# A change to a kernel

A Trainium2 kernel in Tile for eight cores. Each change is traced through the code before it is run; then its result is given, and at the end why.

## The reference

~~~python
import jax, jax.numpy as jnp
from jax import lax
import numpy as np
D_MODEL = 2048
BATCH = 1
SEQ = 256
DEPTH = 1
POOL_WIDTH = D_MODEL // 2
POOL_WINDOWS = (2, 4, 8, 16)
N_POOL_GROUPS = len(POOL_WINDOWS)
POOL_GROUP = POOL_WIDTH // N_POOL_GROUPS
HEAD_DIM = 64
N_Q_HEADS = (D_MODEL - POOL_WIDTH) // HEAD_DIM
N_KV_HEADS = max(N_Q_HEADS // 4, 1)
Q_PER_KV = N_Q_HEADS // N_KV_HEADS
ATTN_WIDTH = N_Q_HEADS * HEAD_DIM
KV_WIDTH = N_KV_HEADS * HEAD_DIM
MIX_WIDTH = POOL_WIDTH + ATTN_WIDTH
IN_WIDTH = POOL_WIDTH + ATTN_WIDTH + 2 * KV_WIDTH
WINDOW = 128
BLOCK = 128
D_FF = (D_MODEL * 11) // 4
CONV_WIDTH = 3
EPS = 1e-6
NEG_INF = -1e30
kernel_name = "hybrid_pool_swa_alibi_convffn_encoder"
def rms_norm(x, g):
    xf = x.astype(jnp.float32)
    y = xf * lax.rsqrt(jnp.mean(xf * xf, axis=-1, keepdims=True) + EPS)
    return (y * g.astype(jnp.float32)).astype(x.dtype)
def alibi_slopes():
    i = np.arange(1, N_Q_HEADS + 1, dtype=np.float32)
    return jnp.asarray(np.power(2.0, -8.0 * i / N_Q_HEADS).astype(np.float32))
def pool_mixer(u, w_pool, pool_scale):
    b, s, _ = u.shape
    uf = u.astype(jnp.float32).reshape(b, s, N_POOL_GROUPS, POOL_GROUP)
    csum = jnp.pad(jnp.cumsum(uf, axis=1), ((0, 0), (1, 0), (0, 0), (0, 0)))
    t = jnp.arange(s)
    means = []
    for g, w in enumerate(POOL_WINDOWS):
        lo = jnp.clip(t - w // 2, 0, s)
        hi = jnp.clip(t + w // 2, 0, s)
        cnt = (hi - lo).astype(jnp.float32)
        c_g = csum[:, :, g]
        win = jnp.take(c_g, hi, axis=1) - jnp.take(c_g, lo, axis=1)
        means.append(win / cnt[None, :, None])
    mean = jnp.stack(means, axis=2)
    d = (mean - uf).astype(u.dtype)
    y = jnp.einsum('bsgc,gcd->bsgd', d, w_pool)
    return y.reshape(b, s, POOL_WIDTH) * pool_scale
def windowed_gqa(q, k, v, sink):
    b, s = q.shape[0], q.shape[1]
    nb = s // BLOCK
    qb = q.reshape(b, nb, BLOCK, N_KV_HEADS, Q_PER_KV, HEAD_DIM)
    qb = jnp.moveaxis(qb, 1, 0)
    pad = ((0, 0), (BLOCK, BLOCK), (0, 0), (0, 0))
    kp = jnp.pad(k, pad)
    vp = jnp.pad(v, pad)
    slopes = alibi_slopes().reshape(N_KV_HEADS, Q_PER_KV)
    sink_l = sink.astype(jnp.float32).reshape(N_KV_HEADS, Q_PER_KV)
    scale = HEAD_DIM ** -0.5
    def one_block(args):
        i, q_i = args
        k_i = lax.dynamic_slice_in_dim(kp, i * BLOCK, 3 * BLOCK, axis=1)
        v_i = lax.dynamic_slice_in_dim(vp, i * BLOCK, 3 * BLOCK, axis=1)
        qpos = i * BLOCK + jnp.arange(BLOCK)
        kpos = i * BLOCK - BLOCK + jnp.arange(3 * BLOCK)
        dist = jnp.abs(qpos[:, None] - kpos[None, :])
        valid = (dist <= WINDOW) & (kpos >= 0)[None, :] & (kpos < s)[None, :]
        logits = jnp.einsum('bqhgd,bkhd->bhgqk', q_i, k_i,
                            preferred_element_type=jnp.float32) * scale
        logits = logits - slopes[None, :, :, None, None] * dist.astype(jnp.float32)
        logits = jnp.where(valid, logits, NEG_INF)
        sink_col = jnp.broadcast_to(sink_l[None, :, :, None, None], logits.shape[:-1] + (1,))
        probs = jax.nn.softmax(jnp.concatenate([logits, sink_col], axis=-1), axis=-1)[..., :-1]
        out = jnp.einsum('bhgqk,bkhd->bqhgd', probs.astype(v.dtype), v_i)
        return out.reshape(b, BLOCK, ATTN_WIDTH)
    outs = lax.map(one_block, (jnp.arange(nb), qb))
    return jnp.moveaxis(outs, 0, 1).reshape(b, s, ATTN_WIDTH)
def conv_ffn(h, w_gate, w_up, conv_w, conv_b, w_down):
    gate = h @ w_gate
    up = h @ w_up
    gp = jnp.pad(gate, ((0, 0), (1, 1), (0, 0)))
    gate = gp[:, :-2] * conv_w[0] + gp[:, 1:-1] * conv_w[1] + gp[:, 2:] * conv_w[2] + conv_b
    return (jax.nn.gelu(gate, approximate=True) * up) @ w_down
def setup_float32(seed: int = 0) -> dict:
    key = jax.random.key(0)
    ks = jax.random.split(key, 16)
    f32 = jnp.float32
    L = DEPTH
    def nrm(k, shape, scale):
        return jax.random.normal(k, shape, f32) * scale
    return {
        "x": jax.random.normal(ks[0], (BATCH, SEQ, D_MODEL), f32),
        "norm_pre_mix": 1.0 + nrm(ks[1], (L, D_MODEL), 0.05),
        "w_in": nrm(ks[2], (L, D_MODEL, IN_WIDTH), D_MODEL ** -0.5),
        "w_pool": nrm(ks[3], (L, N_POOL_GROUPS, POOL_GROUP, POOL_GROUP), POOL_GROUP ** -0.5),
        "pool_scale": 1.0 + nrm(ks[4], (L, POOL_WIDTH), 0.1),
        "attn_sink": nrm(ks[5], (L, N_Q_HEADS), 0.5),
        "w_out": nrm(ks[6], (L, MIX_WIDTH, D_MODEL), MIX_WIDTH ** -0.5),
        "norm_post_mix": 1.0 + nrm(ks[7], (L, D_MODEL), 0.05),
        "norm_pre_ffn": 1.0 + nrm(ks[8], (L, D_MODEL), 0.05),
        "w_gate": nrm(ks[9], (L, D_MODEL, D_FF), D_MODEL ** -0.5),
        "w_up": nrm(ks[10], (L, D_MODEL, D_FF), D_MODEL ** -0.5),
        "conv_w": nrm(ks[11], (L, CONV_WIDTH, D_FF), CONV_WIDTH ** -0.5),
        "conv_b": nrm(ks[12], (L, D_FF), 0.01),
        "w_down": nrm(ks[13], (L, D_FF, D_MODEL), D_FF ** -0.5),
        "norm_post_ffn": 1.0 + nrm(ks[14], (L, D_MODEL), 0.05),
    }
def reference_float32(x, norm_pre_mix, w_in, w_pool, pool_scale, attn_sink, w_out, norm_post_mix,
              norm_pre_ffn, w_gate, w_up, conv_w, conv_b, w_down, norm_post_ffn):
    b, s, _ = x.shape
    for l in range(DEPTH):
        h = rms_norm(x, norm_pre_mix[l])
        p = h @ w_in[l]
        o0 = POOL_WIDTH
        o1 = o0 + ATTN_WIDTH
        o2 = o1 + KV_WIDTH
        u_pool = p[..., :o0]
        q = p[..., o0:o1].reshape(b, s, N_Q_HEADS, HEAD_DIM)
        k = p[..., o1:o2].reshape(b, s, N_KV_HEADS, HEAD_DIM)
        v = p[..., o2:].reshape(b, s, N_KV_HEADS, HEAD_DIM)
        y_pool = pool_mixer(u_pool, w_pool[l], pool_scale[l])
        y_attn = windowed_gqa(q, k, v, attn_sink[l])
        mix = jnp.concatenate([y_pool, y_attn], axis=-1) @ w_out[l]
        x = x + rms_norm(mix, norm_post_mix[l])
        f = rms_norm(x, norm_pre_ffn[l])
        y = conv_ffn(f, w_gate[l], w_up[l], conv_w[l], conv_b[l], w_down[l])
        x = x + rms_norm(y, norm_post_ffn[l])
    return x
_drawn_inputs = setup_float32
def setup_float32(seed=0):
    import zlib
    import numpy as np
    out = dict(_drawn_inputs(seed))
    spreads = {}
    factors = {'attn_sink': 6.867, 'conv_b': 8.0}
    for name, (base, spread) in spreads.items():
        noise = np.random.default_rng([zlib.crc32(name.encode()), seed]).standard_normal(out[name].shape)
        drawn = base * np.exp(spread * noise) if base else spread * noise
        out[name] = __import__('jax').numpy.asarray(drawn.astype(out[name].dtype))
    for name, factor in factors.items():
        out[name] = (out[name] * factor).astype(out[name].dtype)
    return out
def setup_inputs():
    return {k: jnp.asarray(v).astype(jnp.bfloat16) for k, v in setup_float32(0).items()}
def reference(**inputs):
    out = reference_float32(**{k: v.astype(jnp.float32) for k, v in inputs.items()})
    return jax.tree.map(lambda v: v.astype(jnp.bfloat16), out)
~~~

## The kernel

This version passes the check below.

~~~python
import numpy as np
import ml_dtypes
import concourse.bass as bass
import concourse.tile as tile
from concourse import mybir
from contextlib import ExitStack
BF = mybir.dt.bfloat16
F32 = mybir.dt.float32
I32 = mybir.dt.int32
ACTF = mybir.ActivationFunctionType
ALU = mybir.AluOpType
AX = mybir.AxisListType
CORES = [list(range(8))]
D = 2048
EPS = 1e-6
SHARD = ("core_a", "core_b", "hbm")
def input_shard_spec():
    return {
        "w_out": (None, None, SHARD),
        "w_gate": (None, None, SHARD),
        "w_up": (None, None, SHARD),
        "w_down": (None, None, SHARD),
        "conv_w": (None, None, SHARD),
        "conv_b": (None, SHARD),
    }
def _tables():
    cnt = np.zeros((8, 256), np.float32)
    per_core = np.zeros((8, 3), np.float32)
    t = np.arange(256)
    for c in range(8):
        w = (2, 4, 8, 16)[c // 2]
        cnt[c] = np.minimum(t + w // 2, 256) - np.maximum(t - w // 2, 0)
        for h in range(2):
            per_core[c, h] = np.power(np.float32(2.0), np.float32(-8.0) * np.float32(2 * c + h + 1) / 16)
        per_core[c, 2] = ((w - 1) / 2) ** 2
    return cnt, per_core
def kernel(tc, ins, outs):
    nc = tc.nc
    bf = ml_dtypes.bfloat16
    out = outs[0][0]
    x = ins["x"][0]
    w_in = ins["w_in"][0].rearrange("(k p) f -> p k f", p=128)
    w_pool = ins["w_pool"][0]
    w_out = ins["w_out"][0].rearrange("(k p) f -> p k f", p=128)
    w_gate = ins["w_gate"][0].rearrange("(k p) f -> p k f", p=128)
    w_up = ins["w_up"][0].rearrange("(k p) f -> p k f", p=128)
    w_down = ins["w_down"][0].rearrange("(r f) n -> f r n", f=704)
    cnt, per_core = _tables()
    rcnt = np.float32(1.0) / cnt
    rhi = rcnt.astype(bf)
    t_rcnt = nc.inline_tensor(np.stack([rhi, (rcnt - rhi.astype(np.float32)).astype(bf)], axis=1), "c_rcnt")
    ncnt_t = -cnt.reshape(8, 2, 128).transpose(0, 2, 1)
    t_core = nc.inline_tensor(np.ascontiguousarray(np.concatenate([np.repeat(per_core[:, None, :], 128, axis=1), ncnt_t], axis=2)), "c_core")
    pid = nc.partition_id()
    kvh = pid // 2
    V, S, P, T, G = nc.vector, nc.scalar, nc.sync, nc.tensor, nc.gpsimd
    SYNC = mybir.DependencyInfo(mybir.DependencyClass.Sync, mybir.DependencyReason.DATA)
    with ExitStack() as st:
        sb = st.enter_context(tc.tile_pool(name="sb", bufs=1))
        wk = st.enter_context(tc.tile_pool(name="wk", bufs=2))
        ps = st.enter_context(tc.tile_pool(name="ps", bufs=8, space=bass.MemoryType.PSUM))
        pm_cm = tc.tile_pool(name="pm", bufs=1, side="right")
        pm = pm_cm.__enter__()
        pa_cm = tc.tile_pool(name="pa", bufs=1)
        pa = pa_cm.__enter__()
        def bank(dt=F32):
            return ps.tile([128, 512 if dt == F32 else 1024], dt, tag="bank", name="bank")
        tick = sb.tile([1, 8], F32, name="tick")
        def behind(d, inst):
            tc.add_manual_dep(d.ins, inst.ins.name, SYNC, reason="behind the exchange")
        e1a = sb.tile([128, 8, 256], BF, name="e1a")
        e1b = sb.tile([128, 8, 256], BF, name="e1b")
        e2 = [sb.tile([128, 8, 256], BF, name=f"e2_{m}") for m in range(2)]
        e2s = [sb.tile([128, 8, 1], F32, name=f"e2s{t}") for t in range(2)]
        e2t = sb.tile([128, 8, 4], F32, name="e2t")
        e3 = [sb.tile([128, 8, 256], BF, name=f"e3_{j}") for j in range(5)] + [sb.tile([128, 4, 256], BF, name="e3_5")]
        ey = [sb.tile([128, 8, 256], BF, name=f"ey{t}") for t in range(2)]
        es = [sb.tile([128, 8, 2], F32, name=f"es{t}") for t in range(2)]
        cc = st.enter_context(tc.collective(
            replica_groups=CORES, sems=17,
            shared_outs=[t[:] for t in [e1a, e1b, *e2, *e2s, e2t, *e3, *ey, *es]]))
        sems = list(cc.sems)
        st.enter_context(tc.manual_schedule())
        def bcast(dstt, src, view=None, pat="R p f -> S p R f"):
            s = sems.pop(0)
            inc = cc.remote_dma_broadcast_einops(dstt[:] if view is None else view, src, remote_sem=s, repeat=pat)
            cc.wait_inc(s, inc, acquire=[dstt[:]])
            return G.memset(tick[:], 0.0)
        idb = sb.tile([128, 128], BF, name="idb")
        g0r = pa.tile([16, 128], BF, name="g0r")
        S.dma_start(out=g0r[:], in_=ins["norm_pre_mix"][0].rearrange("(k p) -> k p", p=128))
        xn = pa.tile([128, 2, D], BF, name="xn")
        for h in range(2):
            for tt in range(2):
                P.dma_start(out=xn[:, tt, h * 1024:(h + 1) * 1024], in_=x[tt * 128:(tt + 1) * 128, h * 1024:(h + 1) * 1024])
        mhalf = sb.tile([128, 2], F32, name="mhalf")
        G.memset(mhalf[:], -0.5)
        invd = sb.tile([128, 8, 2], F32, name="invd")
        G.memset(invd[:], 1.0 / D)
        delta = pa.tile([128, 2, 256], F32, name="delta")
        G.iota(delta[:], pattern=[[-128, 2], [1, 256]], base=0, channel_multiplier=-1, allow_small_or_imprecise_dtypes=True)
        rcr = pa.tile([2, 256], BF, name="rcr")
        G.dma_start(out=rcr[:], in_=t_rcnt[bass.ds(pid, 1)].rearrange("o p a -> (o p) a"))
        slope = sb.tile([128, 5], F32, name="slope")
        G.dma_start(out=slope[:], in_=t_core[bass.ds(pid, 1)].rearrange("o p a -> (o p) a"))
        sinkb = sb.tile([128, 2], BF, name="sinkb")
        G.dma_start(out=sinkb[:], in_=ins["attn_sink"][0:1, bass.ds(pid * 2, 2)].broadcast_to([128, 2]))
        prow1 = sb.tile([28, 128], BF, name="prow1")
        G.dma_start(out=prow1[0:8, :], in_=ins["pool_scale"][0].rearrange("(k p) -> k p", p=128))
        G.dma_start(out=prow1[8:24, :], in_=ins["norm_pre_ffn"][0].rearrange("(k p) -> k p", p=128))
        G.dma_start(out=prow1[24:26, :], in_=ins["norm_post_mix"][0, bass.ds(pid * 256, 256)].rearrange("(k p) -> k p", p=128))
        G.dma_start(out=prow1[26:28, :], in_=ins["norm_pre_ffn"][0, bass.ds(pid * 256, 256)].rearrange("(k p) -> k p", p=128))
        prow = sb.tile([24, 128], BF, name="prow")
        G.memset(prow[:], 0.0)
        wq = pa.tile([128, 16, 128], BF, name="wq")
        wkk = pa.tile([128, 16, 64], BF, name="wkk")
        wvv = pa.tile([128, 16, 64], BF, name="wvv")
        wpp = pa.tile([128, 16, 128], BF, name="wpp")
        dst = pa.tile([128, 2, 256], BF, name="dst")
        bnd = pa.tile([128, 2, 256], BF, name="bnd")
        def load_in(t, off, n):
            for c in range(2):
                P.dma_start(out=t[:, 8 * c:8 * c + 8, :], in_=w_in[:, 8 * c:8 * c + 8, bass.ds(off, n)])
        load_in(wkk, kvh * 64 + 2048, 64)
        for c0, c1 in ((0, 8), (8, 12), (12, 16)):
            P.dma_start(out=wq[:, c0:c1, :], in_=w_in[:, c0:c1, bass.ds(pid * 128 + 1024, 128)])
        load_in(wvv, kvh * 64 + 2304, 64)
        load_in(wpp, pid * 128, 128)
        wpl = pm.tile([128, 8, 256], BF, name="wpl")
        P.dma_start(out=wpl[:], in_=w_pool.rearrange("g (c p) d -> p (g c) d", p=128))
        wo = pm.tile([128, 16, 256], BF, name="wo")
        P.dma_start(out=wo[:, 0:8, :], in_=w_out[:, 0:8, :])
        P.dma_start(out=wo[:, 8:16, :], in_=w_out[:, 8:16, :])
        g3b = sb.tile([128, 256], BF, name="g3b")
        wrm = sb.tile([128, 512], BF, name="wrm")
        V.memset(wrm[:], 0.0)
        onesf = sb.tile([128, 128], F32, name="onesf")
        V.memset(onesf[:], 1.0)
        onesb = sb.tile([128, 128], BF, name="onesb")
        V.memset(onesb[:], 1.0)
        far = pa.tile([128, 2, 256], F32, name="far")
        adl = pa.tile([128, 2, 256], F32, name="adl")
        d2 = pa.tile([128, 2, 256], F32, name="d2")
        V.tensor_scalar(out=idb[:], in0=delta[:, 0, 0:128], scalar1=0.0, scalar2=None, op0=ALU.is_equal)
        V.scalar_tensor_tensor(out=adl[:], in0=delta[:], scalar=-1.0, in1=delta[:], op0=ALU.mult, op1=ALU.max)
        V.tensor_scalar(out=far[:], in0=adl[:], scalar1=128.0, scalar2=1e33, op0=ALU.is_gt, op1=ALU.mult)
        V.tensor_tensor(out=dst[:], in0=adl[:], in1=far[:], op=ALU.add)
        def warm(n):
            b = bank()
            for _ in range(n):
                T.matmul(b[:], wrm[:, 0:128], wrm[:], start=True, stop=True)
        def rstd(dst_, src, n):
            t = wk.tile([128, 2], F32, name="rs")
            V.tensor_scalar(out=t[:, 0:n], in0=src, scalar1=1.0 / D, scalar2=EPS, op0=ALU.mult, op1=ALU.add)
            G.tensor_tensor(out=dst_, in0=t[:, 0:n], in1=mhalf[:, 0:n], op=ALU.pow)
        def expand(r, exact):
            n = 2 if exact else 1
            hl = wk.tile([128, 2, 2], F32, name="hl")
            hb = wk.tile([128, 2], BF, name="hb")
            if exact:
                V.tensor_copy(out=hb[:], in_=r)
                V.tensor_copy(out=hl[:, 0, :], in_=hb[:])
                V.tensor_tensor(out=hl[:, 1, :], in0=r, in1=hl[:, 0, :], op=ALU.subtract)
            dg = wk.tile([128, 2, 2, 128], BF, name="dg")
            for i in range(n):
                for tt in range(2):
                    V.tensor_scalar(out=dg[:, i, tt, :], in0=idb[:], scalar1=hl[:, i, tt:tt + 1] if exact else r[:, tt:tt + 1], scalar2=None, op0=ALU.mult)
            def spread():
                b = bank()
                for tt in range(2):
                    for i in range(n):
                        T.matmul(b[:, tt * 128:(tt + 1) * 128], onesb[:], dg[:, i, tt, :], start=i == 0, stop=i == n - 1)
                return b[:, 0:256]
            return spread
        warm(7)
        ssx = sb.tile([128, 2, 2], F32, name="ssx")
        pt = bank(BF)
        T.transpose(pt[:, 0:16], g0r[:], idb[0:16, 0:16])
        g0 = sb.tile([128, 16], F32, name="g0")
        for h in range(2):
            for tt in range(2):
                xp = xn[:, tt, h * 1024:(h + 1) * 1024]
                if (h, tt) == (0, 1):
                    junkv = pa.tile([128, 1024], BF, name="junkv")
                    V.tensor_tensor_reduce(out=junkv[:], in0=xp, in1=xp, scale=1.0, scalar=0.0, op0=ALU.mult, op1=ALU.add, accum_out=ssx[:, tt, h:h + 1])
                else:
                    junk = pa.tile([128, 1024], BF, name="junk")
                    S.activation(out=junk[:], in_=xp, func=ACTF.Square, accum_out=ssx[:, tt, h:h + 1])
                if (h, tt) == (0, 0):
                    S.copy(out=g0[:], in_=pt[:, 0:16])
        xT = sb.tile([128, 16, 256], BF, name="xT")
        xg = [pa.tile([128, 4, 256], BF, name=f"xg{q}") for q in range(4)]
        bx = []
        sx = sb.tile([128, 2], F32, name="sx")
        r0 = sb.tile([128, 2], F32, name="r0")
        for q in range(4):
            b = bank(BF).rearrange("p (k s) -> p k s", k=4)
            bx.append(b)
            for kk in range(4):
                for tt in range(2):
                    T.transpose(b[:, kk, tt * 128:(tt + 1) * 128], xn[:, tt, (4 * q + kk) * 128:(4 * q + kk + 1) * 128], idb[:])
            for kk in range(4):
                k = 4 * q + kk
                if q == 3:
                    S.mul(out=xg[q][:, kk, :], in_=b[:, kk, :], mul=g0[:, k:k + 1])
                else:
                    V.tensor_scalar(out=xg[q][:, kk, :], in0=b[:, kk, :], scalar1=g0[:, k:k + 1], scalar2=None, op0=ALU.mult)
            if q == 1:
                V.tensor_tensor(out=sx[:], in0=ssx[:, :, 0], in1=ssx[:, :, 1], op=ALU.add)
                rstd(r0[:], sx[:], 2)
        for i in range(3):
            G.dma_start(out=prow[6 * i:6 * i + 5, :], in_=ins["conv_w"][0, i, 0:640].rearrange("(k p) -> k p", p=128))
        G.dma_start(out=prow[18:23, :], in_=ins["conv_b"][0, 0:640].rearrange("(k p) -> k p", p=128))
        for i in range(3):
            G.dma_start(out=prow[6 * i + 5:6 * i + 6, 0:64], in_=ins["conv_w"][0, i:i + 1, 640:704])
        G.dma_start(out=prow[23:24, 0:64], in_=ins["conv_b"][0:1, 640:704])
        def xgk(k):
            return xg[k // 4][:, k % 4, :]
        def xT_copy(e, q):
            (e.copy if e is S else e.tensor_copy)(out=xT[:, 4 * q:4 * q + 4, :], in_=bx[q])
        bq, bk = bank(), bank()
        for k in (0, 1, 2, 3, 4, 5, 6, 7, 12, 13, 8, 14, 9, 15, 10, 11):
            T.matmul(bk[0:64, 0:256], wkk[:, k, :], xgk(k), start=k == 0, stop=k == 11)
        spread0 = expand(r0[:], True)
        for k in range(16):
            if k == 6:
                br0 = spread0()
            T.matmul(bq[:, 0:256], wq[:, k, :], xgk(k), start=k == 0, stop=k == 15)
        brc = bank()
        T.matmul(brc[:, 0:256], onesb[0:2, :], rcr[:], start=True, stop=True)
        sinkn = sb.tile([128, 2], F32, name="sinkn")
        V.tensor_scalar(out=sinkn[:], in0=sinkb[:], scalar1=-1.0, scalar2=None, op0=ALU.mult)
        lg = pa.tile([128, 2, 2, 257], F32, name="lg")
        for h in range(2):
            for tt in range(2):
                V.tensor_copy(out=lg[:, h, tt, 256:257], in_=sinkn[:, h:h + 1])
        r0b = pa.tile([128, 256], F32, name="r0b")
        V.tensor_copy(out=r0b[:], in_=br0)
        xT_copy(S, 1)
        xT_copy(S, 2)
        bia = pa.tile([128, 2, 2, 256], F32, name="bia")
        for h in range(2):
            S.mul(out=bia[:, h], in_=dst[:], mul=slope[:, h:h + 1])
        xT_copy(S, 3)
        rcb = pa.tile([128, 256], F32, name="rcb")
        S.copy(out=rcb[:], in_=brc[:, 0:256])
        kT = pa.tile([128, 256], BF, name="kT")
        for h in range(2):
            V.tensor_tensor(out=kT[64 * h:64 * h + 64, :], in0=bk[0:64, 0:256], in1=r0b[0:64, :], op=ALU.mult)
        qT = pa.tile([128, 256], BF, name="qT")
        V.scalar_tensor_tensor(out=qT[:], in0=bq[:, 0:256], scalar=-0.125, in1=r0b[:], op0=ALU.mult, op1=ALU.mult)
        xT_copy(V, 0)
        S.activation(out=d2[:], in_=delta[:], func=ACTF.Square, bias=mhalf[:, 0:1])
        ncd = pa.tile([128, 2, 128], BF, name="ncd")
        for tt in range(2):
            G.tensor_scalar(out=ncd[:, tt, :], in0=idb[:], scalar1=slope[:, 3 + tt:4 + tt], scalar2=None, op0=ALU.mult)
        nm = pa.tile([128, 2, 2], F32, name="nm")
        sm = pa.tile([128, 2, 2], F32, name="sm")
        pr = pa.tile([128, 2, 2, 257], BF, name="pr")
        bv = [bank(), bank()]
        def proj_v(c, tts):
            for tt in tts:
                for k in range(8 * c, 8 * c + 8):
                    T.matmul(bv[tt][:, 0:64], xg[k // 4][:, k % 4, tt * 128:(tt + 1) * 128], wvv[:, k, :], start=k == 0, stop=k == 15)
        proj_v(0, (0,))
        bs = []
        for h in range(2):
            hs = slice(64 * h, 64 * h + 64)
            b = bank().rearrange("p (t k) -> p t k", t=2)
            bs.append(b)
            for tt in range(2):
                T.matmul(b[:, tt, :], qT[hs, tt * 128:(tt + 1) * 128], kT[hs, :], start=True, stop=True)
        proj_v(0, (1,))
        proj_v(1, (0, 1))
        bus = [bank(), bank()]
        def pool_p(c, tts, n=8):
            for tt in tts:
                for k in range(n * c, n * c + n):
                    T.matmul(bus[tt][:, 0:128], xg[k // 4][:, k % 4, tt * 128:(tt + 1) * 128], wpp[:, k, :], start=k == 0, stop=k == 15)
        pool_p(0, (0, 1))
        pt1 = bank(BF)
        T.transpose(pt1[:, 0:28], prow1[:], idb[0:28, 0:28])
        wpT = pm.tile([128, 4, 2, 256], BF, name="wpT")
        par1 = sb.tile([128, 28], F32, name="par1")
        bw = []
        def make_wpT(e, g, m):
            i = 2 * g + m
            if e is S:
                S.mul(out=wpT[:, g, m, :], in_=bw[g // 2][:, g % 2, m, :], mul=par1[:, i:i + 1])
            else:
                V.tensor_scalar(out=wpT[:, g, m, :], in0=bw[g // 2][:, g % 2, m, :], scalar1=par1[:, i:i + 1], scalar2=None, op0=ALU.mult)
        hts = [(h, tt) for h in range(2) for tt in range(2)]
        for h, tt in hts:
            V.tensor_tensor_reduce(out=lg[:, h, tt, 0:256], in0=bia[:, h, tt, :], in1=bs[h][:, tt, :], scale=1.0,
                                   scalar=sinkn[:, h:h + 1], op0=ALU.add, op1=ALU.min, accum_out=nm[:, h, tt:tt + 1])
            S.activation(out=pr[:, h, tt, :], in_=lg[:, h, tt, :], func=ACTF.Exp, scale=-1.0, bias=nm[:, h, tt:tt + 1], accum_out=sm[:, h, tt:tt + 1])
        def inv(h, tt):
            V.reciprocal(out=sm[:, h, tt:tt + 1], in_=sm[:, h, tt:tt + 1])
        def normalise(h, tt):
            V.tensor_scalar(out=pr[:, h, tt, 0:256], in0=pr[:, h, tt, 0:256], scalar1=sm[:, h, tt:tt + 1], scalar2=None, op0=ALU.mult)
        inv(0, 0)
        inv(0, 1)
        normalise(0, 0)
        inv(1, 0)
        normalise(0, 1)
        normalise(1, 0)
        inv(1, 1)
        V.tensor_copy(out=par1[:], in_=pt1[:, 0:28])
        normalise(1, 1)
        V.tensor_scalar(out=bnd[:], in0=d2[:], scalar1=slope[:, 2:3], scalar2=None, op0=ALU.is_le)
        vn = pa.tile([128, 2, 64], BF, name="vn")
        for tt in range(2):
            S.mul(out=vn[:, tt, :], in_=bv[tt][:, 0:64], mul=r0[:, tt:tt + 1])
        un = pa.tile([128, 2, 128], BF, name="un")
        pT = [pa.tile([128, 2, 256], BF, name=f"pT{h}") for h in range(2)]
        pool_p(1, (0,))
        for h in range(2):
            b = bank(BF)[:, 0:512].rearrange("p (a q) -> p a q", a=2)
            for a in range(2):
                for tt in range(2):
                    T.transpose(b[:, a, tt * 128:(tt + 1) * 128], pr[:, h, tt, a * 128:(a + 1) * 128], idb[:])
            pool_p(2 + h, (1,), 4)
            if h == 0:
                S.copy(out=pT[0][:], in_=b)
            else:
                V.tensor_copy(out=pT[1][:], in_=b)
        S.mul(out=un[:, 0, :], in_=bus[0][:, 0:128], mul=r0[:, 0:1])
        V.tensor_scalar(out=un[:, 1, :], in0=bus[1][:, 0:128], scalar1=r0[:, 1:2], scalar2=None, op0=ALU.mult)
        def trans_wp(gg):
            b = bank(BF).rearrange("p (g m c) -> p g m c", g=2, m=2)
            bw.append(b)
            for g in range(2):
                for m in range(2):
                    for c in range(2):
                        T.transpose(b[:, g, m, c * 128:(c + 1) * 128], wpl[:, 4 * gg + 2 * g + c, m * 128:(m + 1) * 128], idb[:])
        bo = bank()
        for h in range(2):
            for a in range(2):
                T.matmul(bo[64 * h:64 * h + 64, 0:256], vn[:, a, :], pT[h][:, a, :], start=a == 0, stop=a == 1)
        oT = sb.tile([128, 256], BF, name="oT")
        V.tensor_copy(out=oT[:], in_=bo[:, 0:256])
        bcast(e1b, oT[:])
        we = pm.tile([128, 8, 256], BF, name="we")
        bwe = [None] * 4
        def make_we(g):
            bwe[g] = bank().rearrange("p (c n) -> p c n", c=2)
            for c in range(2):
                for m in range(2):
                    T.matmul(bwe[g][:, c, :], wpT[:, g, m, c * 128:(c + 1) * 128], wo[:, 2 * g + m, :], start=m == 0, stop=m == 1)
        def copy_we(e, g):
            (e.copy if e is S else e.tensor_copy)(out=we[:, 2 * g:2 * g + 2, :], in_=bwe[g][:])
        trans_wp(0)
        trans_wp(1)
        b = bank()
        for tt in range(2):
            T.matmul(b[:, 0:256], un[:, tt, :], bnd[:, tt, :], start=tt == 0, stop=False)
        for tt in range(2):
            T.matmul(b[:, tt * 128:(tt + 1) * 128], un[:, tt, :], ncd[:, tt, :], start=False, stop=tt == 1)
        dT = sb.tile([128, 256], BF, name="dT")
        for i in range(4):
            make_wpT(S, i // 2, i % 2)
        make_wpT(V, 2, 0)
        make_wpT(V, 2, 1)
        V.tensor_tensor(out=dT[:], in0=b[:, 0:256], in1=rcb[:], op=ALU.mult)
        make_wpT(V, 3, 0)
        make_wpT(V, 3, 1)
        tk = bcast(e1a, dT[:])
        for g in (0, 2, 1, 3):
            make_we(g)
            copy_we(V if g // 2 else S, g)
        pa_cm.__exit__(None, None, None)
        pb = st.enter_context(tc.tile_pool(name="pb", bufs=1, reuse_waits="tile"))
        wA = [sb.tile([128, 4, 2, 384], BF, name=f"wA{c}") for c in range(4)]
        wB = [pb.tile([128, 4, 2, 320], BF, name=f"wB{c}") for c in range(4)]
        wC = [pb.tile([128, 4, 128], BF, name=f"wC{c}") for c in range(4)]
        def ffn_loads():
            for c in range(8):
                for gi, w in enumerate((w_gate, w_up)):
                    yield P.dma_start(out=wA[c // 2][:, 2 * (c % 2):2 * (c % 2) + 2, gi, :], in_=w[:, 2 * c:2 * c + 2, 0:384])
            for gi, w in enumerate((w_gate, w_up)):
                for c in range(4):
                    yield P.dma_start(out=wB[c][:, :, gi, :], in_=w[:, 4 * c:4 * c + 4, 384:704])
        loads = ffn_loads()
        behind(next(loads), tk)
        for _ in range(4):
            next(loads)
        xoT = sb.tile([128, 2, 256], BF, name="xoT")
        V.tensor_copy(out=xoT[:], in_=xT[:, bass.ds(pid * 2, 2), :])
        zT = pb.tile([128, 16, 256], BF, name="zT")
        xg2 = pb.tile([128, 6, 256], BF, name="xg2")
        def make_xg2(k):
            S.mul(out=xg2[:, k, :], in_=xT[:, k, :], mul=par1[:, 8 + k:9 + k])
        for k in range(4):
            make_xg2(k)
        bm = [[bank() for _ in range(2)] for _ in range(2)]
        mg1 = sb.tile([128, 2, 2, 128], BF, name="mg1")
        sq = sb.tile([128, 3, 2, 2, 128], BF, name="sq")
        sst = sb.tile([128, 6], F32, name="sst")
        bst = bank()
        def mix(tt, m, attn):
            for k in range(8):
                if attn:
                    T.matmul(bm[tt][m][:, 0:128], wo[:, 8 + k, m * 128:(m + 1) * 128], e1b[:, k, tt * 128:(tt + 1) * 128], start=k == 0, stop=False)
                else:
                    T.matmul(bm[tt][m][:, 0:128], we[:, k, m * 128:(m + 1) * 128], e1a[:, k, tt * 128:(tt + 1) * 128], start=False, stop=k == 7)
        def stat(i, tt):
            for m in range(2):
                T.matmul(bst[:, 2 * i + tt:2 * i + tt + 1], sq[:, i, tt, m, :], onesb[:, 0:1], start=m == 0, stop=m == 1)
        stt = sb.tile([128, 6], F32, name="stt")
        r1 = sb.tile([128, 2], F32, name="r1")
        r1b = [sb.tile([128, 128], BF, name=f"r1b{t}") for t in range(2)]
        dg1 = [sb.tile([128, 128], BF, name=f"dg1{t}") for t in range(2)]
        def sqsum(tt):
            for m in range(2):
                S.activation(out=sq[:, 0, tt, m], in_=bm[tt][m][:, 0:128], func=ACTF.Square)
        def make_mg1(tt, m):
            V.tensor_scalar(out=mg1[:, tt, m, :], in0=bm[tt][m][:, 0:128], scalar1=par1[:, 24 + m:25 + m], scalar2=None, op0=ALU.mult)
        def make_sst(tt):
            V.tensor_scalar(out=sst[:, tt:tt + 1], in0=bst[:, tt:tt + 1], scalar1=1.0 / D, scalar2=EPS / 8, op0=ALU.mult, op1=ALU.add)
        def send(tt):
            bcast(e2s[tt], sst[:, tt:tt + 1])
            return bcast(e2[tt], mg1[:, tt].rearrange("p m t -> p (m t)"))
        def reduce1(tt):
            V.tensor_reduce(out=stt[:, tt:tt + 1], in_=e2s[tt][:, :, 0], axis=AX.X, op=ALU.add)
        def pow1(tt):
            G.tensor_tensor(out=r1[:, tt:tt + 1], in0=stt[:, tt:tt + 1], in1=mhalf[:, 0:1], op=ALU.pow)
        def diag1(tt):
            if tt:
                S.mul(out=dg1[tt][:], in_=idb[:], mul=r1[:, tt:tt + 1])
            else:
                V.tensor_scalar(out=dg1[tt][:], in0=idb[:], scalar1=r1[:, tt:tt + 1], scalar2=None, op0=ALU.mult)
        def expand1(tt):
            bb = [bank() for _ in range(2 - tt)]
            for b in bb:
                T.matmul(b[:, 0:128], onesb[:], dg1[tt][:], start=True, stop=True)
            S.copy(out=r1b[tt][:], in_=bb[-1][:, 0:128])
            return bb[0]
        def e2r(tt, r):
            return e2[tt][:, r, :].rearrange("p (m t) -> p m t", m=2), r1b[tt][:].unsqueeze(1).broadcast_to([128, 2, 128])
        for at in (True, False):
            for m in range(2):
                mix(0, m, at)
        mix(1, 0, True)
        sqsum(0)
        make_xg2(4)
        make_xg2(5)
        stat(0, 0)
        make_mg1(0, 0)
        make_mg1(0, 1)
        make_sst(0)
        tk0 = send(0)
        behind(next(loads), tk0)
        mix(1, 1, True)
        mix(1, 0, False)
        mix(1, 1, False)
        reduce1(0)
        pow1(0)
        sqsum(1)
        make_mg1(1, 0)
        diag1(0)
        make_mg1(1, 1)
        warm(1)
        br1 = expand1(0)
        stat(0, 1)
        make_sst(1)
        warm(3)
        gel = sb.tile([1, 1], F32, name="gel")
        S.activation(out=gel[:], in_=par1[0:1, 0:1], func=ACTF.Gelu_apprx_tanh)
        tk1 = send(1)
        f = pb.tile([128, 16, 256], BF, name="f")
        tf = sb.tile([128, 2, 3, 2, 128], BF, name="tf")
        def make_t(tt, r, e=V):
            a, b_ = e2r(tt, r)
            e.tensor_tensor(out=tf[:, tt, r], in0=a, in1=b_, op=ALU.mult)
        def make_f1(tt, r, m):
            ts = slice(tt * 128, (tt + 1) * 128)
            k = 2 * r + m
            V.scalar_tensor_tensor(out=f[:, k, ts], in0=tf[:, tt, r, m, :], scalar=par1[:, 8 + k:9 + k], in1=xg2[:, k, ts], op0=ALU.mult, op1=ALU.add)
        def make_f(tt, r):
            ts = slice(tt * 128, (tt + 1) * 128)
            t = wk.tile([128, 2, 128], BF, name="ft")
            a, b_ = e2r(tt, r)
            V.tensor_tensor(out=t[:], in0=a, in1=b_, op=ALU.mult)
            V.tensor_tensor(out=zT[:, 2 * r:2 * r + 2, ts], in0=t[:], in1=xT[:, 2 * r:2 * r + 2, ts], op=ALU.add)
            for k in (2 * r, 2 * r + 1):
                S.mul(out=f[:, k, ts], in_=zT[:, k, ts], mul=par1[:, 8 + k:9 + k])
        pm_cm.__exit__(None, None, None)
        pd = st.enter_context(tc.tile_pool(name="pd", bufs=1, side="right", reuse_waits="tile"))
        wd = [pd.tile([128, 8 if j < 5 else 4, 256], BF, name=f"wd{j}") for j in range(6)]
        def load_wd(j, e=P):
            return e.dma_start(out=wd[j][:], in_=w_down[128 * j:128 * j + 128, :, :])
        def make_sq1(t2):
            G.tensor_tensor(out=sq[:, 1, t2], in0=mg1[:, t2], in1=xoT[:, :, t2 * 128:(t2 + 1) * 128], op=ALU.mult)
        order = [(0, 0), (0, 1), (0, 2), (1, 0), (1, 1), (1, 2), (0, 3), (1, 3)]
        order += [(tt, 2 * c + i) for c in range(2, 4) for tt in range(2) for i in range(2)]
        make_t(0, 1, G)
        for m in range(2):
            V.scalar_tensor_tensor(out=tf[:, 1, 0, m, :], in0=br1[:, 0:128], scalar=par1[:, 8 + m:9 + m], in1=e2[0][:, 0, m * 128:(m + 1) * 128], op0=ALU.mult, op1=ALU.mult)
            if m:
                reduce1(1)
            V.tensor_tensor(out=f[:, m, 0:128], in0=tf[:, 1, 0, m, :], in1=xg2[:, m, 0:128], op=ALU.add)
        pow1(1)
        make_sq1(0)
        make_sq1(1)
        make_f1(0, 1, 0)
        make_f1(0, 1, 1)
        diag1(1)
        make_t(0, 2)
        make_f1(0, 2, 0)
        make_f1(0, 2, 1)
        behind(next(loads), tk1)
        for _ in range(6):
            next(loads)
        bg = [[bank(), bank()] for _ in range(3)]
        s2 = sb.tile([128, 2], F32, name="s2")
        r2 = sb.tile([128, 2], F32, name="r2")
        r2b = sb.tile([128, 256], F32, name="r2b")
        par = sb.tile([128, 24], F32, name="par")
        for i, (tt, r) in enumerate(order):
            ts = slice(tt * 128, (tt + 1) * 128)
            if i == 3:
                for t2 in range(2):
                    stat(1, t2)
                    stat(2, t2)
                S.copy(out=sst[:, 2:6], in_=bst[:, 2:6])
                tk2 = bcast(e2t, sst[:, 2:6])
                behind(next(loads), tk2)
                for d in loads:
                    pass
                P.dma_start(out=g3b[:], in_=ins["norm_post_ffn"][0:1, bass.ds(pid * 256, 256)].broadcast_to([128, 256]))
                for j in range(4):
                    if j < 3:
                        load_wd(2 * j)
                    for r_ in (2 * j, 2 * j + 1):
                        P.dma_start(out=wd[5][16 * r_:16 * r_ + 16], in_=w_down[640:704, r_, :].rearrange("(g p) n -> p g n", g=4))
                make_f(*order[6])
                make_t(0, 0, G)
                for t2 in range(2):
                    for r2_ in range(3):
                        ts2 = slice(t2 * 128, (t2 + 1) * 128)
                        G.tensor_tensor(out=zT[:, 2 * r2_:2 * r2_ + 2, ts2], in0=tf[:, t2, r2_], in1=xT[:, 2 * r2_:2 * r2_ + 2, ts2], op=ALU.add)
            for k in (2 * r, 2 * r + 1):
                for j in range(3):
                    if i == 1 and k == 3 and j == 1:
                        expand1(1)
                        for t2 in range(2):
                            S.activation(out=sq[:, 2, t2], in_=mg1[:, t2], func=ACTF.Square)
                        make_t(1, 1, G)
                        make_t(1, 2, G)
                        make_t(1, 0)
                        for r_ in range(3):
                            make_f1(1, r_, 0)
                            make_f1(1, r_, 1)
                    for gi in range(2):
                        T.matmul(bg[j][gi][:, ts], wA[k // 4][:, k % 4, gi, j * 128:(j + 1) * 128], f[:, k, ts], start=i == 0 and k == 0, stop=i == 15 and k == 15)
            if 7 <= i + 4 < 16:
                make_f(*order[i + 4])
            if i == 3:
                pt = bank(BF)
                T.transpose(pt[:, 0:24], prow[:], idb[0:24, 0:24])
                V.tensor_copy(out=par[:], in_=pt[:, 0:24])
            if i == 7:
                V.tensor_reduce(out=stt[:, 2:6], in_=e2t[:].rearrange("p r s -> p s r"), axis=AX.X, op=ALU.add)
                V.tensor_tensor(out=s2[:], in0=r1[:], in1=stt[:, 4:6], op=ALU.mult)
                V.scalar_tensor_tensor(out=s2[:], in0=stt[:, 2:4], scalar=2.0, in1=s2[:], op0=ALU.mult, op1=ALU.add)
                V.tensor_tensor(out=s2[:], in0=s2[:], in1=r1[:], op=ALU.mult)
                V.tensor_tensor(out=s2[:], in0=s2[:], in1=sx[:], op=ALU.add)
                V.tensor_scalar(out=s2[:], in0=s2[:], scalar1=0.0, scalar2=None, op0=ALU.max)
                rstd(r2[:], s2[:], 2)
            if i == 9:
                for c in range(4):
                    for gi in range(2):
                        G.tensor_copy(out=wC[c][:, :, gi * 64:(gi + 1) * 64], in_=wB[c][:, :, gi, 256:320])
            if i == 10:
                spread2 = expand(r2[:], True)
            if i == 12:
                load_wd(1, S)
                load_wd(3, S)
            if i == 13:
                V.tensor_copy(out=r2b[:], in_=spread2())
        wk3 = st.enter_context(tc.tile_pool(name="wk3", bufs=3))
        stage = {}
        def tail1(j, gate, up, n):
            gs = wk3.tile([128, 258], F32, name="gs")
            V.memset(gs[:, 0:1], 0.0)
            V.memset(gs[:, 257:258], 0.0)
            V.tensor_tensor(out=gs[0:n, 1:257], in0=gate, in1=r2b[0:n, :], op=ALU.mult)
            c = wk3.tile([128, 256], F32, name="c")
            S.activation(out=c[0:n, :], in_=gs[0:n, 1:257], func=ACTF.Identity, scale=par[0:n, 6 + j:7 + j], bias=par[0:n, 18 + j:19 + j])
            us = wk3.tile([128, 256], F32, name="us")
            if n == 128:
                S.copy(out=us[:], in_=up)
                G.tensor_tensor(out=us[:], in0=us[:], in1=r2b[:], op=ALU.mult)
            else:
                V.tensor_tensor(out=us[0:n, :], in0=up, in1=r2b[128 - n:128, :], op=ALU.mult)
            stage[j] = (gs, c, us, n)
        def tail2(j):
            gs, c, us, n = stage[j]
            V.scalar_tensor_tensor(out=c[0:n, :], in0=gs[0:n, 0:256], scalar=par[0:n, j:j + 1], in1=c[0:n, :], op0=ALU.mult, op1=ALU.add)
            V.scalar_tensor_tensor(out=c[0:n, :], in0=gs[0:n, 2:258], scalar=par[0:n, 12 + j:13 + j], in1=c[0:n, :], op0=ALU.mult, op1=ALU.add)
            S.activation(out=c[0:n, :], in_=c[0:n, :], func=ACTF.Gelu_apprx_tanh)
        def tail3(j):
            gs, c, us, n = stage[j]
            a = sb.tile([128, 256], BF, name=f"a{j}")
            V.tensor_tensor(out=a[0:n, :], in0=c[0:n, :], in1=us[0:n, :], op=ALU.mult)
            if j < 5:
                return bcast(e3[j], a[:])
            else:
                bcast(e3[j], a[0:64, :].rearrange_multi_partition("(g p) t -> g p t", p=16), pat="R g p t -> S (R p) g t")
        def bgt(j):
            tail1(j, bg[j][0][:, 0:256], bg[j][1][:, 0:256], 128)
        bgt(0)
        bgt(1)
        tail2(0)
        bgt(2)
        tail2(1)
        tail3(0)
        tail2(2)
        tail3(1)
        tail3(2)
        for j in range(3, 5):
            bb = [bank(), bank()]
            for gi in range(2):
                for k in range(16):
                    T.matmul(bb[gi][:, 0:256], wB[k // 4][:, k % 4, gi, (j - 3) * 128:(j - 2) * 128], f[:, k, :], start=k == 0, stop=k == 15)
            tail1(j, bb[0][:, 0:256], bb[1][:, 0:256], 128)
            tail2(j)
            if j == 3:
                tail3(3)
        b = bank()
        for k in range(16):
            T.matmul(b[:, 0:256], wC[k // 4][:, k % 4, :], f[:, k, :], start=k == 0, stop=k == 15)
        tail3(4)
        tail1(5, b[0:64, 0:256], b[64:128, 0:256], 64)
        tail2(5)
        tail3(5)
        bd = [[bank(), bank()] for _ in range(2)]
        def down(tt, j, lo=0, hi=8):
            n = 8 if j < 5 else 4
            for r, h in [(r, h) for r in range(lo, hi) for h in range(2)] if j < 5 else [(r, h) for h in range(2) for r in range(n)]:
                    T.matmul(bd[tt][h][:, 0:128], e3[j][:, r, tt * 128:(tt + 1) * 128], wd[j][:, r, h * 128:(h + 1) * 128], start=(j == 0 and r == 0), stop=(j == 5 and r == n - 1))
        for a in ((0, 0), (1, 0), (0, 1), (1, 1), (0, 2), (1, 2), (0, 3), (1, 3, 0, 3), (0, 4), (0, 5), (1, 3, 3, 8), (1, 4), (1, 5)):
            down(*a)
        bf2 = [[bank() for _ in range(4)]]
        def put_z(tt, cs):
            for c in cs:
                for kk in range(4):
                    T.matmul(bf2[tt][c][:, kk * 128:(kk + 1) * 128], zT[:, 4 * c + kk, tt * 128:(tt + 1) * 128], idb[:], start=kk == 0, stop=c == 0 and kk == 3)
        s3 = sb.tile([128, 2], F32, name="s3")
        s3j = sb.tile([128, 8, 2], F32, name="s3j")
        r3 = sb.tile([128, 2], F32, name="r3")
        dg3 = sb.tile([128, 2, 128], BF, name="dg3")
        def send_y(tt):
            ym = wk.tile([128, 256], BF, name="ym")
            ss = wk.tile([128, 2], F32, name="ss")
            jk = wk.tile([128, 256], BF, name="jk")
            for h in range(2):
                hs = slice(128 * h, 128 * h + 128)
                V.tensor_tensor(out=ym[:, hs], in0=bd[tt][h][:, 0:128], in1=g3b[:, hs], op=ALU.mult)
                S.activation(out=jk[:, hs], in_=bd[tt][h][:, 0:128], func=ACTF.Square, accum_out=ss[:, h:h + 1])
            bcast(es[tt], ss[:])
            bcast(ey[tt], ym[:])
        def rstd3(tt):
            V.tensor_tensor_reduce(out=s3j[:], in0=es[tt][:], in1=invd[:], scale=1.0, scalar=EPS,
                                   op0=ALU.mult, op1=ALU.add, accum_out=s3[:, tt:tt + 1])
            G.tensor_tensor(out=r3[:, tt:tt + 1], in0=s3[:, tt:tt + 1], in1=mhalf[:, 0:1], op=ALU.pow)
        def diag3(tt):
            V.tensor_scalar(out=dg3[:, tt, :], in0=idb[:], scalar1=r3[:, tt:tt + 1], scalar2=None, op0=ALU.mult)
        o = [sb.tile([128, 8, 256], BF, name=f"o{t}") for t in range(2)]
        def final(tt, hh, how, q, r0_=0, r1_=2):
            rr = slice(2 * hh + r0_, 2 * hh + r1_)
            ob = bf2[tt][hh].rearrange("p (r c) -> p r c", r=2)[:, r0_:r1_, :]
            yin = ey[tt][:, rr, :]
            if how is None:
                V.scalar_tensor_tensor(out=o[tt][:, rr, :], in0=yin, scalar=r3[:, tt:tt + 1], in1=ob, op0=ALU.mult, op1=ALU.add)
            else:
                T.matmul(bf2[tt][hh][:], dg3[:, tt, :], yin, start=False, stop=True)
                (how.copy if how is S else how.tensor_copy)(out=o[tt][:, rr, :], in_=ob)
            q.dma_start(out=out[tt * 128:(tt + 1) * 128, rr.start * 256:rr.stop * 256], in_=o[tt][:, rr, :].rearrange("p r c -> p (r c)"))
        put_z(0, range(4))
        send_y(0)
        rstd3(0)
        send_y(1)
        diag3(0)
        final(0, 0, None, P)
        rstd3(1)
        final(0, 1, S, P)
        final(0, 2, V, P)
        final(0, 3, S, S)
        bf2.append([bank() for _ in range(4)])
        put_z(1, range(4))
        diag3(1)
        final(1, 0, None, P, 0, 1)
        final(1, 0, None, P, 1, 2)
        final(1, 1, S, G)
        final(1, 2, V, P)
        final(1, 3, S, S)
~~~

## The check

Each version is built for the chip and then run in the instruction-level simulator with its race detector on. The run must end, and the outputs must be finite and agree with the reference within bounds. A version can fail by a data race, a semaphore race, a deadlock, NaN or inf, wrong values, a read of memory that it has not written, or a refusal by the build. The simulator fills memory that was never written with NaN and refuses most reads of bytes that still belong to an earlier tile. Tile gives a tile its slot at its first write; tiles of one tag take their slots in the order in which the code first writes them, while other ready work may be reordered; a deadlock over slots is found when the kernel is built.

## Change 1, to the kernel above

~~~diff
--- before.py
+++ after.py
@@ -459,11 +459,17 @@
         make_mg1(1, 0)
         diag1(0)
         make_mg1(1, 1)
-        warm(1)
-        br1 = expand1(0)
+        bg = [[bank(), bank()] for _ in range(3)]
+        def early(k):
+            for j in range(3):
+                for gi in range(2):
+                    T.matmul(bg[j][gi][:, 0:128], wA[0][:, k, gi, j * 128:(j + 1) * 128], xg2[:, k, 0:128], start=k == 0, stop=False)
+        early(0)
         stat(0, 1)
         make_sst(1)
-        warm(3)
+        br1 = expand1(0)
+        early(1)
+        early(2)
         gel = sb.tile([1, 1], F32, name="gel")
         S.activation(out=gel[:], in_=par1[0:1, 0:1], func=ACTF.Gelu_apprx_tanh)
         tk1 = send(1)
@@ -493,25 +499,24 @@
             G.tensor_tensor(out=sq[:, 1, t2], in0=mg1[:, t2], in1=xoT[:, :, t2 * 128:(t2 + 1) * 128], op=ALU.mult)
         order = [(0, 0), (0, 1), (0, 2), (1, 0), (1, 1), (1, 2), (0, 3), (1, 3)]
         order += [(tt, 2 * c + i) for c in range(2, 4) for tt in range(2) for i in range(2)]
-        make_t(0, 1, G)
-        for m in range(2):
-            V.scalar_tensor_tensor(out=tf[:, 1, 0, m, :], in0=br1[:, 0:128], scalar=par1[:, 8 + m:9 + m], in1=e2[0][:, 0, m * 128:(m + 1) * 128], op0=ALU.mult, op1=ALU.mult)
-            if m:
+        make_t(0, 2, G)
+        for k in range(4):
+            r, m = divmod(k, 2)
+            to = tf[:, 1, 0, 0, :] if k == 3 else f[:, k, 0:128]
+            V.scalar_tensor_tensor(out=to, in0=br1[:, 0:128], scalar=par1[:, 8 + k:9 + k], in1=e2[0][:, r, m * 128:(m + 1) * 128], op0=ALU.mult, op1=ALU.mult)
+            if k == 2:
                 reduce1(1)
-            V.tensor_tensor(out=f[:, m, 0:128], in0=tf[:, 1, 0, m, :], in1=xg2[:, m, 0:128], op=ALU.add)
+            if k == 3:
+                V.tensor_tensor(out=f[:, k, 0:128], in0=to, in1=xg2[:, k, 0:128], op=ALU.add)
         pow1(1)
         make_sq1(0)
         make_sq1(1)
-        make_f1(0, 1, 0)
-        make_f1(0, 1, 1)
         diag1(1)
-        make_t(0, 2)
         make_f1(0, 2, 0)
         make_f1(0, 2, 1)
         behind(next(loads), tk1)
         for _ in range(6):
             next(loads)
-        bg = [[bank(), bank()] for _ in range(3)]
         s2 = sb.tile([128, 2], F32, name="s2")
         r2 = sb.tile([128, 2], F32, name="r2")
         r2b = sb.tile([128, 256], F32, name="r2b")
@@ -535,6 +540,7 @@
                         P.dma_start(out=wd[5][16 * r_:16 * r_ + 16], in_=w_down[640:704, r_, :].rearrange("(g p) n -> p g n", g=4))
                 make_f(*order[6])
                 make_t(0, 0, G)
+                make_t(0, 1, G)
                 for t2 in range(2):
                     for r2_ in range(3):
                         ts2 = slice(t2 * 128, (t2 + 1) * 128)
@@ -552,7 +558,7 @@
                             make_f1(1, r_, 0)
                             make_f1(1, r_, 1)
                     for gi in range(2):
-                        T.matmul(bg[j][gi][:, ts], wA[k // 4][:, k % 4, gi, j * 128:(j + 1) * 128], f[:, k, ts], start=i == 0 and k == 0, stop=i == 15 and k == 15)
+                        T.matmul(bg[j][gi][:, ts], wA[k // 4][:, k % 4, gi, j * 128:(j + 1) * 128], f[:, k, ts], start=False, stop=i == 15 and k == 15)
             if 7 <= i + 4 < 16:
                 make_f(*order[i + 4])
             if i == 3:
~~~

### Trace

1. The hunks, in order.
   - Hunk 1 removes `warm(1)` and `warm(3)`. It creates the six `bg` PSUM tiles (tag "bank", bufs=8) earlier and adds `early(k)`, which multiplies `wA[0][:, k]` by `xg2[:, k, 0:128]` into `bg` columns 0:128 for k = 0, 1, 2. `expand1(0)` moves behind `make_sst(1)`.
   - Hunk 2 changes how `f[:, 0..3, 0:128]` is made. `make_t(0, 2, G)` replaces `make_t(0, 1, G)`, and `make_f1(0, 1, *)` and the later V `make_t(0, 2)` are gone. `tf[:, 1, 0, 0, :]` serves as scratch for k = 3, and the later `bg` line is deleted.
   - Hunk 3 adds `make_t(0, 1, G)` at i == 3.
   - Hunk 4 sets `start=False` on every main gate/up matmul.

2. Are the operands of `early` written in time? `wA[0]` holds k rows 0 to 3. The generator yields c=0 gate, c=0 up, c=1 gate, c=1 up, c=2 gate as its first five loads, taken by `behind(next(loads), tk)` and `for _ in range(4)`. So `wA[0][:, 0:4, :, :]` is traced as written before `early(0)`. `xg2[:, 0..3]` comes from `for k in range(4): make_xg2(k)`. Each operand is bf16 in SBUF, and the output is 128 fp32 columns in one bank. This closes.

3. Does the accumulation still begin properly? `start=k == 0` in `early(0)` clears the written bits of each of the six banks and overwrites columns 0:128. `early(1)` and `early(2)` add there. The main loop at i = 0 (tt=0, r=0) adds with `start=False`. At i = 3 (tt=1, r=0) columns 128:256 are met first. The Trainium skill's page on PSUM says that a first matmul clears bits over the whole 2 KiB bank and that a later one without the flag overwrites where the bit is clear. So k = 0 overwrites columns 128:256, and k = 1 onward adds. The stop at i = 15, k = 15 is unchanged. This closes.

4. How many banks are live around `expand1(0)`? `bm[0]` is finished after `sqsum(0)` and `make_mg1(0, *)`. `bm[1]` is finished after `sqsum(1)` and `make_mg1(1, 1)`. `bst` stays live until `S.copy(out=sst[:, 2:6], in_=bst[:, 2:6])` at i == 3. The new `bg` takes six and `expand1(0)` takes two: 1 + 6 + 2 = 9 against 8 slots. The second `expand1` bank must therefore wait for a release, and neither `bst` nor `bg` can give one soon.

5. Is that wait a cycle? The release that can come is that of `bb[0]`, returned as `br1`, after the V reads for k = 0..3. With T stopped at the second bank, S stops at `S.copy(out=r1b[0]...)` and G eventually stops at `make_t(0, 2, G)`, which reads `r1b[0]`.
   V needs `br1` (written in the first bank), `e2[0]` (from `send(0)`), `par1`, `xg2`, and at k == 2 `reduce1(1)`, hence `e2s[1]`. `send(1)` needs `make_sst(1)`, which needs `stat(0, 1)`; T issues that before `expand1(0)`. It also needs `mg1[:, 1]`, which is already made. None of these printed data dependences leads back to `bb[1]`.
   With other ready work allowed past the blocked bank, V frees `br1` at k = 3 and T continues. The printed lines do not say on which queue the broadcast is issued or how strictly `manual_schedule()` binds the order between engines. If the exchange were issued on S, or the order were strictly the code's, this ninth bank would be a deadlock. It is a possible failure, not one the printed lines settle.

6. Are the scratch and `tf` accesses sound? At k = 3, `to` is `tf[:, 1, 0, 0, :]`. It is written by V and read by the following V add, and Tile supplies the dependence. `make_t(1, 0)` rewrites that region later and is ordered behind that read. At i == 3, `zT` reads `tf[:, t2, 0..2]`: `(0,2)` comes from the earlier G op, `(0,0)` and `(0,1)` from the two G ops just before, and `(1,0..2)` from the i == 1 block. All six are written before the read. GpSimd's operands here (`e2`, `r1b`, `xT`, `tf`) are in SBUF. This closes.

7. What does `f[:, k, 0:128]` now contain? `for k in range(4)` gives:
   - k = 0: `to = f[:, 0, 0:128]` receives `br1 * par1[8] * e2[0][:, 0, 0:128]`, and no add follows.
   - k = 1: the same, with `par1[9]` and r = 0, m = 1.
   - k = 2: the same, with `par1[10]` and r = 1, m = 0; `reduce1(1)` follows.
   - k = 3: the product goes to scratch and `if k == 3:` adds `xg2[:, 3, 0:128]`, so this row is complete.

   k = 4 and 5 come from `make_f1(0, 2, 0)` and `make_f1(0, 2, 1)`, which add `xg2`. So for tokens 0 to 127 rows k = 0, 1, 2 lack the term x·g, while every other row and all of tokens 128 to 255 hold x·g + mix·r·g.

8. Does every reader of those rows get the missing term elsewhere? The `bg` accumulators do: `early(0)`, `early(1)`, `early(2)` add `wA` times `xg2` for exactly those three rows and tokens, covering feature columns 0:384 of gate and up.
   Columns 384:704 are different. They are computed after the loop:
   `T.matmul(bb[gi][:, 0:256], wB[k // 4][:, k % 4, gi, (j - 3) * 128:(j - 2) * 128], f[:, k, :], start=k == 0, stop=k == 15)` for j = 3 and 4, and
   `T.matmul(b[:, 0:256], wC[k // 4][:, k % 4, :], f[:, k, :], ...)` for j = 5.
   Both take all 256 tokens of `f[:, k, :]`, including k = 0, 1, 2, and start in fresh banks. `early` touches only `wA[0]`.

9. Could a later line complete `f`? `make_f` runs on `order[6]` onward, beginning with `(0, 3)`. For tt = 0 it therefore writes only k >= 6. The `make_f1(1, r_, *)` calls write tokens 128:256. The new `make_t(0, 1, G)` writes `tf`, and the loop after it writes `zT`. Nothing writes `f[:, 0..2, 0:128]` again, so the term is missing from the second group.

10. How large is the error? For tokens 0 to 127, 3 of the 16 contraction blocks lose their x part in 320 of the 704 features per core, in both gate and up. x and the normalised mix are of similar size, so roughly half the energy of 3/16 of the input is lost: about sqrt(0.09), or 0.3, of those features' magnitude. `r2` is still formed from complete sums and does not compensate. The values pass through the convolution and gelu into `e3[3]`, `e3[4]`, `e3[5]` and the down projection. `norm_post_ffn` brings y to order one, so the output error is of order 0.1 or more, far above bf16 rounding. Everything remains finite.

11. Weighing. The missing x·g term in columns 384:704 is certain on every schedule that reaches the outputs. The nine-bank demand is a serious second suspicion and would be met earlier, in the build, if the schedule could not let V pass the blocked T and S work. On the traced dependences it resolves as a stall. The forecast is finite but wrong values, with a slot deadlock as the alternative.

Verdict before the run: it gives wrong values (chance of passing: 2 in 100).

### Result

The version gave wrong values.

~~~text
AssertionError: relative error 1.170558e-01 > 2e-2
assert 0.11705579511058097 < 0.02
~~~

## Trying a fix

Steps 7 to 9 found it: `f[:, 0..2, 0:128]` reaches the `wB` and `wC` matmuls without `xg2`. The message's 1.170558e-01 against 2e-2 fits step 10's estimate. These three rows must be completed after the main loop has read them, so that `early` can stay.

~~~diff
--- before.py
+++ after.py
@@ -575,4 +575,6 @@
                 rstd(r2[:], s2[:], 2)
             if i == 9:
+                for k_ in range(3):
+                    make_f1(0, *divmod(k_, 2))
                 for c in range(4):
                     for gi in range(2):
~~~

At i == 9, `make_f1` rebuilds rows 0, 1 and 2 from `tf`, which `make_t(0, 0, G)` and `make_t(0, 1, G)` filled at i == 3. The main loop read these rows at i = 0 and 1, so columns 0:384 count `xg2` once, and Tile orders the rewrite behind those reads. No tile or bank is added. A new V wait leads back to no later T work. A second numerical fault hidden by the first remains the small risk. Chance of passing: 92 in 100.

The patched version passed the check.

The run confirms that the three `make_f1` calls at `i == 9` bring the outputs within bounds while `early` stays; the patched version was not run on a chip. The patch cures the fault: it rebuilds rows 0, 1 and 2 before the `wB` and `wC` matmuls read them. It gives up no part of the change and costs three more V operations. The printed code shows no other reader that lacks the term.

## Why change 1 failed

The deciding rule comes from the code: every reader of a shortened value needs the omitted term, either beside its own sum or in the value before it reads. `early` serves the `bg` banks alone. In the kernel before the change, the add of `xg2` for m = 0 and 1 and `make_f1` completed rows 0 to 5, and `make_f` wrote rows 6 to 15 from the full sum in `zT`, so no reader met a partial one. A chip would compute the same wrong sums.

The trace in hindsight. The forecast was right, by the real cause. Steps 7 to 9 decided it and hold: which rows lack the term, which readers get no compensation, and that no later line writes them. Step 10's estimate of order 0.1 at the output agrees with the measured error; its 0.3 in the affected features was not measured. Step 5 left a slot deadlock open, because the queue of the broadcast and the freedom of the schedule are not printed. Both runs reached the comparison of outputs, so the nine-bank demand (1 + 6 + 2 against 8 slots) did not deadlock. The patched version keeps that demand and passes.

To carry over. When a change moves one term of a stored operand into a separate early accumulation, list every later reader of that operand and check that each one gets the term exactly once, either beside its own sum or in the operand that it reads.
